# A change to a kernel

A Trainium2 kernel in raw Bass. Each change is traced through the code before it is run; then its result is given, and at the end why.

## The inputs

From the reference program:

~~~python
D_MODEL = 1024
BATCH = 1
SEQ = 256
DEPTH = 1
PLE_DIM = 256
EPS = 1e-6
GLA_HEADS = 4
GLA_DK = D_MODEL // 2 // GLA_HEADS
GLA_DV = D_MODEL // GLA_HEADS
GLA_RANK = 16
GLA_TAU = 16.0
GLA_CHUNK = 64
GLA_QK_W = GLA_HEADS * GLA_DK
GLA_V_W = GLA_HEADS * GLA_DV
ATT_GROUPS = ((128, 1), (512, 4), (2048, 16))
ATT_HEADS_PER_GROUP = 4
ATT_HEAD_DIM = 128
N_ATT_GROUPS = len(ATT_GROUPS)
N_ATT_HEADS = N_ATT_GROUPS * ATT_HEADS_PER_GROUP
ATT_W = ATT_HEADS_PER_GROUP * ATT_HEAD_DIM
ATT_BLOCK = 128
REL_BUCKETS = 32
REL_MAX_DIST = 2048
D_FF = 4 * D_MODEL
NEG_INF = -1e30
SPLIT_SIZES = (GLA_QK_W, GLA_QK_W, GLA_V_W, GLA_V_W, GLA_RANK,
               N_ATT_GROUPS * 3 * ATT_W, 2 * D_MODEL)
IN_COLS = sum(SPLIT_SIZES)
DEPTH_2 = 2
CHUNK = 64
N_MIXERS = 2
N_CONV_LAYERS = (DEPTH_2 + 1) // 2
N_MLA_LAYERS = DEPTH_2 // 2
D_FF_2 = 2816
FFN_RES_WEIGHT = 0.5
CONV_WIDTH = 31
N_HEADS = 8
QK_NOPE = 128
QK_ROPE = 64
V_HEAD = 128
Q_LORA = 512
KV_LORA = 256
Q_BLOCK = 128
def setup_inputs(seed=0):
    out = dict(first_inputs(seed))
    for name, value in second_inputs(seed + 1).items():
        if name != "x":
            out[name + "_2"] = value
    return out
def setup_inputs(seed=0):
    import zlib
    import numpy as np
    out = dict(_drawn_inputs(seed))
    spreads = {}
    factors = {'ln1': 3.483,
     'b_a': 3.555,
     'gla_gn': 7.559,
     'ln2': 3.054,
     'ln3': 54.508,
     'ffn_norm1_2': 5.117,
     'mix_norm_2': 4.343,
     'ffn_norm2_2': 5.973,
     'conv_norm_2': 4.15,
     'mla_q_norm_2': 8.0,
     'mla_kv_norm_2': 8.0,
     'final_norm_2': 8.084}
    for name, (base, spread) in spreads.items():
        noise = np.random.default_rng([zlib.crc32(name.encode()), seed]).standard_normal(out[name].shape)
        drawn = base * np.exp(spread * noise) if base else spread * noise
        out[name] = __import__('jax').numpy.asarray(drawn.astype(out[name].dtype))
    for name, factor in factors.items():
        out[name] = (out[name] * factor).astype(out[name].dtype)
    return out
~~~

## The kernel

This version passes the check below. Parts that the changes do not touch are left out, as marked.

~~~python
from contextlib import ExitStack
import numpy as np
import concourse.bass as bass
from concourse import mybir
F32 = mybir.dt.float32
F32R = mybir.dt.float32r
BF16 = mybir.dt.bfloat16
I32 = mybir.dt.int32
ACT = mybir.ActivationFunctionType
ALU = mybir.AluOpType
AX_X = mybir.AxisListType.X
P = 128
D = 1024
T = 256
NT = T // P
NC = D // P
EPS = 1e-6
W = 256
RING = 8
ROUND_AHEAD = 5
REST_AHEAD = 4
PLE = 256
GLA_H, GLA_DK, GLA_DV, GLA_RANK, GLA_CHUNK = 4, 128, 256, 16, 64
GLA_QK, GLA_V = GLA_H * GLA_DK, GLA_H * GLA_DV
ATT_GROUPS = ((128, 1), (512, 4), (2048, 16))
ATT_G, ATT_H, HD = 3, 4, 128
ATT_W = ATT_H * HD
REL_BUCKETS, REL_MAX_DIST = 32, 2048
NEG = -1e30
FF1, FF2 = 4 * D, 2816
CONV_W = 31
# ... lines 32 to 34 left out
BIAS_N = 384
# ... lines 36 to 39 left out
GAINS = (("ln1", 8), ("ln2", 8), ("ln3", 8), ("gla_gn", 8), ("ln_f", 8), ("ffn_norm1_2", 16),
         ("mix_norm_2", 16), ("ffn_norm2_2", 16), ("conv_norm_2", 8), ("mla_q_norm_2", 4),
         ("mla_kv_norm_2", 2), ("final_norm_2", 8))
GAIN_AT, _n = {}, 0
for _name, _c in GAINS:
    GAIN_AT[_name] = _n
    _n += _c
GAIN_N = _n
COPIES = [(h, q) for h in range(4) for q in range(4)]
COPIES_ACT, COPIES_DVE, COPIES_POOL = COPIES[0:5], COPIES[5:12], COPIES[12:16]
SILENT = ("conv", "ffn1_up0", )
# ... lines 51 to 58 stand in the diff
    out = np.zeros((REL_BUCKETS + 1, ATT_G, BIAS_N), np.float32)
    exact = REL_BUCKETS // 2
    for g, (win, dil) in enumerate(ATT_GROUPS):
        for j in range(BIAS_N):
# ... lines 63 to 84 left out
class Phase:
    def __init__(self, name, src, groups, kns, moving, evac, layout="F", width=W, loop=None):
        self.name, self.src, self.groups, self.kns = name, src, groups, kns
# ... lines 88 to 97 left out
    def halves(self, g):
# ... lines 99 to 101 left out
def program(nc, a, out):
    with ExitStack() as ctx:
        def sb(name, shape, dt=F32):
            return ctx.enter_context(nc.sbuf_tensor(name, shape, dt))
        def sem(name):
            return ctx.enter_context(nc.semaphore(name))
        guard = nc.sbuf_tensor("plain", [P, 64, T], F32)
        plain = guard.__enter__()
# ... lines 110 to 115 left out
        xa = sb("xa", [P, NC, 2, T], F32R)
        x = sb("x", [P, NC, T])
        extra = sb("extra", [P, 12, T])
        val = sb("val", [P, 2, T])
        lohalf = sb("lohalf", [P, 2, 2, T])
        t1 = sb("t1", [P, 2, T])
# ... lines 122 to 127 stand in the diff
        rstd2 = sb("rstd2", [P, T])
        root_tok = sb("root_tok", [P, NT])
        half_tok = sb("half_tok", [P, NT])
        sum_tok = sb("sum_tok", [P, NT, 4])
        rstd_tok = sb("rstd_tok", [P, NT])
        ident = sb("ident", [P, P])
        ones = sb("ones", [P, P])
        tri = sb("tri", [P, P])
        flip = sb("flip", [P, P])
        gain = sb("gain", [P, GAIN_N])
        taps = sb("taps", [P, 2 * P])
        quad = sb("quad", [P, 32])
        ropec = sb("ropec", [P, 1 + P])
        cos = sb("cos", [P, T])
        sin = sb("sin", [P, T])
        consts = sb("consts", [P, 3])
        gain_both = sb("gain_both", [P, NC])
        gain_sq = sb("gain_sq", [P, NC])
        blast = sb("blast", [P, 16])
# ... lines 147 to 150 left out
        wa2 = sbias[0:GLA_RANK + 1, 1, 0:2, :].rearrange("p a b -> p (a b)")
        ha = sbias[0:32, 1, 2, :]
        stat = sb("stat", [P, 24])
        gain_rows = logit[0:GAIN_N, 0:P]
        dw_rows = sbias[:, 0, 0, :]
        relrow = t1[0:REL_BUCKETS + 1, 0, 0:ATT_G * ATT_H]
        onehot = probT[0:REL_BUCKETS + 1, :]
        posi = t1[:, 1, :].bitcast(I32)
        bias_dram = nc.dram_tensor("bias_rows", (ATT_G, ATT_H, BIAS_N), F32, kind="Internal").ap()
        ps = ctx.enter_context(nc.psum_tensor("ps", [P, 2, 2, 512], F32))
        misc = ctx.enter_context(nc.psum_tensor("misc", [P, 4, 512], F32))
        misc_flat = misc[:, :, :].rearrange("p a b -> p (a b)")
        def units(u, n=1):
            return plain[:, u:u + n, :] if u < 64 else extra[:, u - 64:u - 64 + n, :]
        def unit(u):
            return units(u)[:, 0, :]
        def flat(u, n=1):
            return plain[:, u:u + n, :].rearrange("p a b -> p (a b)")
        def bcast(ap, n):
            return ap.unsqueeze(1).to_broadcast([P, n, ap.shape[-1]])
        relout = flat(56, 5)[0:ATT_H, 0:ATT_G * BIAS_N]
        def rows(ap):
            return ap.rearrange("(k p) n -> p k n", p=P)
        def cols(ap, at=0, width=W):
# ... lines 175 to 186 left out
        w_in = a["w_in"][0]
# ... lines 188 to 266 left out
        after = {"w_out": "mlp1", "mlp2": "w_pg", "pw2": "ffn2_up0", "ffn1_down0": "pw1", "ffn2_down0": "ffn1_up1",
                 "ffn1_down1": "mla_a", "w_o": "ffn2_up1"}
# ... lines 269 to 310 left out
        s_rows = sem("s_rows")
        s_setup = sem("s_setup")
# ... lines 313 to 334 left out
        ready = sem("ready")
        gate_in = sem("gate_in")
        gate_out = sem("gate_out")
        new_x = sem("new_x")
        squared = sem("squared")
        summed = sem("summed")
        norm_sum = sem("norm_sum")
        norm_root = sem("norm_root")
# ... lines 343 to 348 stand in the diff
        s_pe = sem("s_pe")
        s_dv = sem("s_dv")
        s_ac = sem("s_ac")
        order = {"pe": {}, "dv": {}, "ac": {}}
        def name_steps(engine, names):
            for n in names:
# ... lines 355 to 372 stand in the diff
        def pe_did(e, n):
            e.wait_ge(s_pe, order["pe"][n])
        def dv_did(e, n):
            e.wait_ge(s_dv, order["dv"][n])
        def ac_did(e, n):
            e.wait_ge(s_ac, order["ac"][n])
        def locate(s):
            return blocks[s]
# ... lines 381 to 400 stand in the diff
                    sp.dma_start(gain_row, a["final_norm_2"].partition_broadcast(P)).then_inc(s_gain_row, 16)
                if s0 >= RING:
                    sp.wait_ge(used, lin(s0 - RING + 1, RING, i))
# ... lines 404 to 409 left out
                for c, n, src in pieces:
                    sp.dma_start(raw[:, s0 % RING, 0:kn, 1, c:c + n], src).then_inc(raw_landed[s0 % RING], 16)
# ... lines 412 to 422 left out
            for h in range(2):
                for t in range(NT):
                    sp.wait_ge(scaled_act if t else scaled_dve, h + 1)
                    sp.dma_start(out[0][t * P:(t + 1) * P, h * D // 2:(h + 1) * D // 2],
                                 out_tok[:, t, h * D // 2:(h + 1) * D // 2]).then_inc(s_out, 16)
            sp.wait_ge(s_out, 16 * 4)
# ... lines 429 to 433 left out
        def _(pe):
            mm = nc.tensor.matmul
            def product_group(p, g, i, per, first):
# ... lines 437 to 440 left out
                for j, kn in enumerate(p.kns):
# ... lines 442 to 444 left out
                    for kk in range(kn):
# ... lines 446 to 450 left out
                        for c in range(p.width // P):
# ... lines 452 to 456 left out
                            if p.halves(g):
                                still, both = (wh, mov) if F else (mh, wboth)
                                mm(o, still, both.rearrange("p h t -> p (h t)"), start=st, stop=False,
                                   skip_group_check=True)
                                still, moves = (wl, mh) if F else (ml, wh)
                                last = mm(o[:, T:2 * T], still, moves, start=False, stop=en, skip_group_check=True)
                            else:
                                terms = [(wh, mh), (wh, ml), (wl, mh)] if F else [(mh, wh), (ml, wh), (mh, wl)]
                                for n, (still, moves) in enumerate(terms):
                                    last = mm(o[:, 0:T], still, moves, start=st and n == 0, stop=en and n == 2,
                                              skip_group_check=True)
# ... lines 468 to 480 left out
            def norm_sum_step(name, width=2, token=False):
# ... lines 482 to 485 left out
                for c in range(2):
                    last = mm(misc[:, 3, 0:T], ones[:, :], acc[:, c, :], start=(c == 0), stop=(c == 1),
                              skip_group_check=True)
                if token:
                    for t in range(NT):
                        for c in range(2):
                            last = mm(misc[:, 3, T + t:T + t + 1], acc[:, c, t * P:(t + 1) * P], ones[:, 0:1],
                                      start=False, stop=(c == 1), skip_group_check=True)
# ... lines 494 to 522 stand in the diff
                    last.then_inc(s_pe, 1)
                if k == "cum":
                    dv_did(pe, "log")
                    for h in range(GLA_H):
# ... lines 527 to 530 left out
                    last.then_inc(s_pe, 1)
                if k == "scores":
# ... lines 533 to 538 left out
                    last.then_inc(s_pe, 1)
# ... lines 540 to 543 left out
                    last.then_inc(s_pe, 1)
                if k in ("upd0", "upd2"):
                    ac_did(pe, "ktok")
                    dv_did(pe, "attn")
                    for n in range(2) if k == "upd0" else (2,):
# ... lines 549 to 551 left out
                        for h in range(GLA_H):
                            at = (n % 2) * 1024 + h * GLA_DV
                            last = mm(misc_flat[:, at:at + GLA_DV],
                                      flat(40, 4)[r:r + GLA_CHUNK, (h * NT + t) * P:(h * NT + t + 1) * P],
                                      plain[r:r + GLA_CHUNK, 8 + 2 * h + t, :],
                                      start=True, stop=True, skip_group_check=True)
# ... lines 558 to 583 stand in the diff
                if step == "qk":
                    o0, o1 = logit_banks(ng, par)
                    for g in range(ng):
                        for t, o in ((0, o0[:, g * P:(g + 1) * P]), (1, o1[:, g * T:(g + 1) * T])):
# ... lines 588 to 591 left out
                            if masked:
                                last = mm(o[:, t * P:(t + 1) * P], mask[:, 0, :], mask[:, 1, :], start=False, stop=True,
                                          skip_group_check=True)
                    last.then_inc(s_pe, 1)
                if step == "pT":
# ... lines 597 to 601 left out
                    last.then_inc(s_pe, 1)
                if step == "pv":
                    ac_did(pe, f"{name}.pT")
                    o = misc[:, 3, 0:T] if ng > 1 else ps[:, 0, par % 2, 0:T]
                    for g in range(ng):
                        mm(o[:, 0:P], value(g, 0), p0[:, g * P:(g + 1) * P], start=(g == 0), stop=False,
                           skip_group_check=True)
# ... lines 609 to 613 left out
                    last.then_inc(s_pe, 1)
# ... lines 615 to 635 left out
            def rope_turns():
# ... lines 637 to 642 left out
                mm(misc[:, 2, 0:T], ropec[:, 1:1 + P], plain[:, 6, :], start=True, stop=True).then_inc(s_pe, 1)
            def mla_head(h, step):
# ... lines 645 to 648 left out
                if step == "pv":
                    if h < 2:
                        pe.wait_ge(kept, by["ukv_v"].kept0 + 4)
                    else:
                        pe.wait_ge(ready, by["w_o"].ready + h - 1)
# ... lines 654 to 659 left out
            def tokens_of_x(t):
                if t == 0:
                    pe.wait_ge(new_x, new_x_at["ffn2_up1"] + 4)
                for k in range(NC):
                    last = transpose_to(misc_flat[:, t * D + k * P:t * D + (k + 1) * P], x[:, k, t * P:(t + 1) * P])
                last.then_inc(s_pe, 1)
            for p in phases:
                for groups, turns in p.segments():
# ... lines 668 to 672 left out
                    for g in groups:
# ... lines 674 to 679 left out
                            rope_turns()
                        if g == 0 and p.name in norm_at:
                            norm_sum_step(norm_at[p.name], token=p.name in ("ha", "ffn2_up1"))
                        if p.name == "ffn2_up1" and g in (18, 19):
# ... lines 684 to 689 stand in the diff
                            att_head(g // 2 - 1 if g else 3, "pv")
                        if p.name == "gates":
                            att_head(g // 2, "pT" if g % 2 else "qk")
                        if p.name == "w_pg" and g == 2:
# ... lines 694 to 698 left out
                            last.then_inc(s_pe, 1)
                        if p.name == "w_pg" and g == 3:
# ... lines 701 to 703 left out
                            last.then_inc(s_pe, 1)
# ... lines 705 to 721 left out
        def _(act):
            act_fn = nc.scalar.activation
            mine = [0]
            def step(ins):
                mine[0] += 1
                ins.then_inc(actq, 1)
                act.wait_ge(actq, mine[0])
            sides = [0]
            def settle():
                sides[0] += 1
                act.wait_ge(s_ac, sides[0])
            def round_block(p, g, j, s0, i):
                slot, kn = s0 % RING, p.kns[j]
                act.wait_ge(raw_landed[slot], lin(landed[s0], 16, i))
                nc.scalar.copy(wsplit[:, slot, 0:kn, 0, 0:p.width], raw[:, slot, 0:kn, 1, 0:p.width]
                               ).then_inc(hi_done, 1)
# ... lines 738 to 759 left out
            def square_pair(name, c, src):
                q = pairs[name][0] + c
                if name == "conv":
                    pe_did(act, f"conv{c}")
                else:
                    act.wait_ge(new_x, new_x_at[name] + (0 if name in SILENT else c + 1))
                if q >= 2:
                    act.wait_ge(summed, q - 1)
                if name == "ln_f":
                    for k in range(2):
                        last = act_fn(sq[:, q % 2, k, :], src[:, k, :], ACT.Square,
                                      scale=gain_sq[:, 2 * c + k:2 * c + k + 1])
                    last.then_inc(squared, 1)
                else:
                    act_fn(sq[:, q % 2, :, :], src, ACT.Square).then_inc(squared, 1)
# ... lines 775 to 784 left out
            def evacuate(p, g, i, per):
# ... lines 786 to 788 left out
                if kind == "func":
                    n = p.gate0 + g
                    act.wait_ge(gate_in, n + 1)
                    act_fn(units(p.evac[2] + 2 * g, 2), t1[:, :, :], p.evac[1]).then_inc(gate_out, 1)
# ... lines 793 to 799 left out
                if kind == "out":
                    for t in range(NT):
                        act.wait_ge(new_tok, 2 * g + t + 1)
                        act_fn(sq[:, g % 2, t, :], x_tok[:, t, g * W:(g + 1) * W], ACT.Square,
                               accum_out=sum_tok[:, t, g:g + 1]).then_inc(squared_tok, 1)
                if kind == "keep_sq":
                    square_pair("cq" if g < 2 else "ckv", g % 2, units(2 * g, 2))
            def gla_step(k):
                if k == "z":
                    dv_did(act, "abs")
                    step(act_fn(flat(28, 4), flat(28, 4), ACT.Exp, scale=-1.0))
                    nc.scalar.activation(flat(28, 4), flat(28, 4), ACT.Ln, bias=1.0).then_inc(s_ac, 1)
                    settle()
                if k == "cum":
                    dv_did(act, "b")
                    act_fn(flat(40, 4), flat(36, 4), ACT.Exp)
                    act_fn(flat(44, 4), flat(36, 4), ACT.Exp, scale=-1.0).then_inc(s_ac, 1)
# ... lines 817 to 819 left out
                    act_fn(flat(48, 4), flat(48, 4), ACT.Exp).then_inc(s_ac, 1)
                    settle()
                if k == "scores":
                    pe_did(act, "koutT")
                    dv_did(act, "gla_in")
                    nc.scalar.copy(flat(40, 4), misc_flat[:, 1024:2048]).then_inc(s_ac, 1)
# ... lines 826 to 836 stand in the diff
                l0, l1, p0, p1, st = softmax_places(ng, par)
                if what == "exp":
                    dv_did(act, f"{name}.max")
                    o0, o1 = logit_banks(ng, par) if ng == 1 else (l0, l1)
                    act_fn(l0, o0, ACT.Exp, bias=st[:, 2:3], accum_out=st[:, 4:5])
                    act_fn(l1, o1, ACT.Exp, bias=st[:, 3:4], accum_out=st[:, 5:6]).then_inc(s_ac, 1)
                    settle()
                if what == "pT":
                    pe_did(act, f"{name}.pT")
                    o0, o1 = probT_banks(ng, par)
# ... lines 847 to 861 stand in the diff
                        with act.Fori(0, turns) as i:
                            for g in groups:
                                for j in range(len(p.kns)):
                                    ahead(p, g, j, i)
                                evacuate(p, g, i, len(groups))
                        continue
                    for g in groups:
# ... lines 869 to 872 left out
                        if p.name == "ffn2_up1" and g in (19, 20):
                            t = g - 19
                            pe_did(act, f"xtok{t}")
                            nc.scalar.copy(x_tok[:, t, :], misc_flat[:, t * D:(t + 1) * D]).then_inc(s_ac, 1)
                        if p.name == "w_pg" and g == 0:
                            dv_did(act, "lnf_gain")
                            act_fn(gain_sq[:, :], gain_sq[:, :], ACT.Sqrt, bias=consts[:, 0:1]).then_inc(s_ac, 1)
# ... lines 880 to 884 left out
                        if (p.name == "gates" and g % 2 == 0 and g) or (p.name == "y_gla" and g == 0):
                            attend(f"att{g // 2 - 1 if g else 3}", ATT_G, "pT")
                        if p.name == "pw1" and g in (2, 4, 6):
                            shift_copies(g // 2 - 1)
# ... lines 889 to 894 stand in the diff
                            attend(f"mla{g}", 1, "exp", g)
                        if p.name == "ffn1_up0" and g < 2:
                            for c in (2 * g, 2 * g + 1):
                                square_pair("ffn1_up0", c, x[:, 2 * c:2 * c + 2, :])
                        if p.name == "pw1" and g in (4, 6):
                            square_pair("conv", g // 2 - 2, misc[:, g // 2 - 2, :].rearrange("p (k t) -> p k t", k=2))
                if p.name == "pw1":
# ... lines 902 to 905 left out
                    for i in range(4):
                        dv_did(act, f"convn{i}")
                        for c in (2 * i, 2 * i + 1):
                            at = GAIN_AT["conv_norm_2"] + c
                            last = act_fn(plain[:, c, :], plain[:, c, :], ACT.Silu, scale=gain[:, at:at + 1])
                        last.then_inc(s_ac, 1)
# ... lines 912 to 920 left out
            act_fn(root_tok[:, :], half_tok[:, :], ACT.Sqrt, bias=consts[:, 0:1], scale=1.0 / D).then_inc(s_ac, 1)
            dv_did(act, "out")
            for h in range(2):
                part = out_tok[:, 1, h * D // 2:(h + 1) * D // 2]
                act_fn(part, part, ACT.Copy, scale=rstd_tok[:, 1:2]).then_inc(scaled_act, 1)
        @block.vector
        def _(v):
            vec = nc.vector
            TT, TS, STT = vec.tensor_tensor, vec.tensor_scalar, vec.scalar_tensor_tensor
            mine = [0]
            loop = [None, 0]
            halves = [0, 0]
            def step(ins):
                mine[0] += 1
                ins.then_inc(dve, 1)
                v.wait_ge(dve, lin(mine[0], loop[1], loop[0]))
            def done(name, ins):
                ins.then_inc(s_dv, 1)
                v.wait_ge(s_dv, order["dv"][name])
            def keep(p, g, ins):
                ins.then_inc(kept, 1)
                v.wait_ge(kept, p.kept0 + g + 1)
            def rest_block(p, g, j, s0, i):
                slot, kn = s0 % RING, p.kns[j]
                v.wait_ge(hi_done, lin(s0 + 1, RING, i))
                TT(wsplit[:, slot, 0:kn, 1, 0:p.width], raw[:, slot, 0:kn, 1, 0:p.width],
                   wsplit[:, slot, 0:kn, 0, 0:p.width].bitcast(F32), ALU.subtract).then_inc(lo_done, 1)
            def ahead(p, g, j, i):
                s = p.block(g, j) + REST_AHEAD
                if i is None:
                    if s < len(blocks):
                        rest_block(*locate(s), s, None)
                else:
# ... lines 954 to 966 stand in the diff
            def split(dst, src, n):
                step(vec.tensor_copy(dst[:, :, 0, :], src))
                TT(dst[:, :, 1, :], src, dst[:, :, 0, :].bitcast(F32), ALU.subtract).then_inc(ready, n)
                halves[0] += n
            def norm_step(name, dst=rstd, token=False):
# ... lines 972 to 974 left out
                vec.reciprocal(dst[:, :], root[:, :]).then_inc(norm_read, 1)
                v.wait_ge(norm_read, norms[name] + 1)
            def evacuate(p, g, i, per):
                kind, nch, G = p.evac[0], p.width // P, p.group0 + g
                r2 = bcast(rstd[:, :], nch)
                total = ps[:, G % 2, 0:nch, 0:T]
                def taken():
                    if not p.halves(g):
                        v.sem_inc(val_done, 1)
                if p.halves(g):
                    v.wait_ge(lohalf_done, lin(p.low0 + g + 1, per, i))
                    after_split()
                    TT(val[:, :, :], total, lohalf[:, G % 2, :, :], ALU.add).then_inc(val_done, 1)
# ... lines 988 to 995 left out
                if kind == "keep":
                    r = rstd2 if p.name in ("ukv_nope",) else rstd
                    scale = p.evac[2] if len(p.evac) > 2 else 1.0
# ... lines 999 to 1001 left out
                if kind == "keep_sq":
                    name, c = ("cq" if g < 2 else "ckv"), g % 2
                    TT(units(2 * g, 2), total, r2, ALU.mult).then_inc(new_x, 1)
                    v.wait_ge(new_x, new_x_at[name] + c + 1)
# ... lines 1006 to 1111 left out
            def gla_step(k):
# ... lines 1113 to 1143 left out
                    done("st0", vec.tensor_copy(flat(52, 4), misc_flat[:, 0:1024]))
                if k == "upd2":
                    for n in (1, 2):
                        pe_did(v, f"upd{n}")
                        for h in range(GLA_H):
                            at = (n % 2) * 1024 + h * GLA_DV
                            ins = STT(plain[:, 52 + n * 4 + h, :], plain[:, 48 + n * 4 + h, :],
# ... lines 1151 to 1171 stand in the diff
                        done("og", ins)
            def attend(name, ng, what, dst=None, par=0):
                l0, l1, _, _, st = softmax_places(ng, par)
                if what == "max":
# ... lines 1176 to 1199 left out
            def rope():
                for n in range(2):
# ... lines 1202 to 1206 left out
                    ins = TT(q, q, t1[:, :, :], ALU.add)
                    if n == 0:
                        step(ins)
                done("rope_q", ins)
                pe_did(v, "rope_k")
# ... lines 1212 to 1250 stand in the diff
                    split(parts[:, 18:22, :, :], units(20, 4), 4)
                if p.name == "pw1":
                    v.wait_ge(used, p.block0)
                for groups, turns in p.segments():
# ... lines 1255 to 1270 left out
                    for g in groups:
# ... lines 1272 to 1296 left out
                                attend(f"mla{g}", 1, "max", par=g)
                            if 1 <= g < 3:
                                attend(f"mla{g - 1}", 1, "norm", par=g - 1)
# ... lines 1300 to 1307 stand in the diff
                            if h == 3:
                                split(parts[:, 24:28, :, :], units(60, 4), 4)
                if p.name == "pw1":
# ... lines 1311 to 1333 left out
            for h in range(2):
                part = out_tok[:, 0, h * D // 2:(h + 1) * D // 2]
                TS(part, part, rstd_tok[:, 0:1], None, ALU.mult).then_inc(scaled_dve, 1)
        @block.gpsimd
        def _(pl):
            gp = nc.gpsimd
            mine = [0]
            def step(ins):
                mine[0] += 1
                ins.then_inc(pool, 1)
                pl.wait_ge(pool, mine[0])
# ... lines 1345 to 1350 stand in the diff
            step(gp.memset(relrow[REL_BUCKETS:REL_BUCKETS + 1, :], 1.0))
            step(gp.memset(consts[:, 0:1], EPS))
            for n, value in ((0, 1.0), (1, NEG)):
# ... lines 1354 to 1367 left out
            gp.memset(ones[:, :], 1.0).then_inc(const_ready, 1)
            def shift_copies(n):
# ... lines 1370 to 1375 left out
                pl.wait_ge(copied_pool, n + 1)
# ... lines 1377 to 1381 left out
            for name, (q0, n) in pairs.items():
                if name == "mlp1":
# ... lines 1384 to 1386 left out
                    pl.wait_ge(s_rel, 16)
# ... lines 1388 to 1439 left out
TWO_PI = 6.283185307179586
MAGIC = 12582912.0
PI_A = 6.28125
PI_B = float(np.float32(round((TWO_PI - PI_A) * 2 ** 18) / 2 ** 18))
PI_C = float(np.float32(TWO_PI - PI_A - PI_B))
# ... lines 1445 to 1467 left out
~~~

## The check

Each version is built for the chip and then run in the instruction-level simulator with its race detector on. The run must end, and the outputs must be finite and agree with the reference within bounds. A version can fail by a data race, a semaphore race, a deadlock, NaN or inf, wrong values, a read of memory that it has not written, or a refusal by the build. The simulator fills memory that was never written with NaN and refuses most reads of bytes that still belong to an earlier tile. The race detector takes semaphore waits and drains, with what follows from them, as order. Queue order serves between TensorE's matmuls and transposes, except in the row-tile case below; on another engine it does not order a compute instruction's write after an earlier compute instruction's read, whatever the distance. It also counts as data races, when nothing orders them, two engines on one PSUM bank and 32-partition quadrant, reads included; two matmuls from different row tiles of one tiling mode into one bank and quadrant; and two Pool instructions in which different Q7 cores both read or both write the same 16 partitions, the cores being counted from each operand's start partition. A wait on an engine's compute instruction covers its earlier compute instructions. Most reads of SBUF or PSUM bytes last written under another tensor's name are refused, padding included.

## Change 1, to the kernel above

~~~diff
--- before.py
+++ after.py
@@ -51,8 +51,7 @@
 ATT_AT = {2: (64, 68, 72), 0: (32, 36, 44), 1: (40, 48, 56)}
 GLA_AT = {("gla_k", 0): "z", ("gla_k", 1): "log", ("gla_v", 0): "cum", ("gla_v", 1): "q'", ("gla_v", 2): "kdec",
           ("gla_v", 3): "scores", ("att_q2", 0): "upd0", ("att_q2", 1): "upd2", ("att_k2", 0): "o",
-          ("att_k2", 1): "osq", ("att_v2", 0): "osum", ("att_v2", 1): "r0", ("hr", 0): "r1", ("hr", 1): "r2",
-          ("hr", 2): "r3", ("att_q0", 0): "og0", ("att_q0", 1): "og1"}
+          ("att_k2", 1): "on0", ("att_v2", 0): "on1", ("att_v2", 1): "oT", ("att_q0", 0): "og0", ("att_q0", 1): "og1"}
 WIDE = (["gla_q", "gla_k", "gla_v", "mlp1", "mlp2"] + [f"att_{w}{g}" for w in "qkv" for g in range(3)]
         + [f"ffn{n}_{w}{i}" for n in (1, 2) for w in ("up", "down") for i in range(2)])
 def bias_table():
@@ -122,6 +121,7 @@
         work = sb("work", [P, 5, T])
         t2, gated = work[:, 0:2, :], work[:, 2:4, :]
         sq = sb("sq", [P, 2, 2, T])
+        gained = sb("gained", [P, 2, T])
         acc = sb("acc", [P, 2, T])
         root = sb("root", [P, T])
         rstd = sb("rstd", [P, T])
@@ -343,6 +343,7 @@
         norm_read = sem("norm_read")
         kept = sem("kept")
         const_ready = sem("const_ready")
+        ident_ready = sem("ident_ready")
         dve = sem("dve")
         actq = sem("actq")
         pool = sem("pool")
@@ -355,18 +356,18 @@
                 order[engine][n] = len(order[engine]) + 1
         def heads(*stages):
             return [f"mla{i - late}.{name}" for i in range(MLA_H + 4) for name, late in stages if 0 <= i - late < MLA_H]
-        name_steps("pe", ["gainT", "rel"] + [f"xT{c}" for c in range(4)]
-                   + ["z", "cum", "scores", "koutT", "upd0", "upd1", "upd2", "o", "osum", "att0.qk"]
+        name_steps("pe", ["gainT"] + [f"xT{c}" for c in range(4)]
+                   + ["rel", "z", "cum", "scores", "koutT", "upd0", "upd1", "upd2", "o", "oT", "att0.qk"]
                    + [n for h in range(3) for n in (f"att{h}.pT", f"att{h}.pv", f"att{h + 1}.qk")]
                    + ["att3.pT", "att3.pv", "pT", "tapsT", "conv0", "conv1", "conv2", "conv3", "rope_q0", "rope_q1", "rope_k"]
                    + heads(("qk", 0), ("pT", 2), ("pv", 3)) + ["xtok0", "xtok1"])
-        name_steps("dv", ["gain", "rel", "trig", "setup", "z", "abs", "log", "b", "blast", "gla_in", "attn"]
-                   + ["st0", "st1", "st2", "osq", "og"]
+        name_steps("dv", ["gain", "rel", "z", "abs", "log", "b", "blast", "gla_in", "attn"]
+                   + ["st0", "st1", "st2", "trig", "on0", "on1", "setup", "og"]
                    + [f"att{h}.{s}" for h in range(ATT_H) for s in ("max", "norm", "o")]
                    + ["lnf_gain", "ple_free", "taps", "lnf0", "lnf1", "lnf2", "lnf3", "glu0", "glu1", "glu2", "glu3"] + [f"convn{i}" for i in range(4)]
                    + ["rope_q", "rope_k"]
                    + heads(("max", 0), ("norm", 1)) + ["outsum", "out"])
-        name_steps("ac", ["trig", "log", "expb", "expd", "ktok", "o", "oroot"]
+        name_steps("ac", ["log", "expb", "expd", "ktok", "o", "oroot", "trig"]
                    + [f"att{h}.{s}" for h in range(ATT_H) for s in ("exp", "pT")]
                    + ["lnf_gain"] + ["conv0", "conv1", "conv2", "conv3"] + heads(("exp", 0), ("pT", 2))
                    + ["xtok0", "xtok1", "outroot"])
@@ -381,20 +382,8 @@
         block = ctx.enter_context(nc.Block())
         @block.sync
         def _(sp):
-            at = 0
-            for name, n in GAINS:
-                v = a[name]
-                v = v if len(v.shape) == 1 else v.rearrange("a n -> (a n)")
-                sp.dma_start(gain_rows[at:at + n, :], v.rearrange("(c p) -> c p", p=P)).then_inc(s_rows, 16)
-                at += n
             sp.dma_start(flat(0, 8).rearrange("p (t n) -> p t n", t=NT),
                          a["x"][0].rearrange("(t p) n -> p t n", p=P)).then_inc(s_x, 16)
-            sp.dma_start(ropec[:, :], a["rope_c"]).then_inc(s_setup, 16)
-            sp.dma_start(posi, a["positions_2"][0].partition_broadcast(P)).then_inc(s_setup, 16)
-            sp.dma_start(onehot, a["bias_c"].rearrange("b g j -> b (g j)")).then_inc(s_setup, 16)
-            sp.dma_start(relrow[0:REL_BUCKETS, :], a["rel_bias"]).then_inc(s_setup, 16)
-            sp.dma_start(wa2[0:GLA_RANK, :], a["w_a2"][0]).then_inc(s_setup, 16)
-            sp.dma_start(wa2[GLA_RANK:GLA_RANK + 1, :], a["b_a"]).then_inc(s_setup, 16)
             def load(p, g, j, s0, i, per):
                 if p.name == "w_o" and g == 3 and j == 0:
                     sp.wait_ge(used, by["uq_nope"].block0)
@@ -494,29 +483,30 @@
                 last.then_inc(norm_sum, 1)
             def transpose_to(dst, src, n=P):
                 return nc.tensor.transpose(dst, src, ident[0:n, 0:n])
-            pe.wait_ge(const_ready, 1)
+            pe.wait_ge(ident_ready, 1)
             pe.wait_ge(s_rows, 16 * len(GAINS))
             transpose_to(ps[:, 0, 0, 0:GAIN_N], gain_rows, GAIN_N).then_inc(s_pe, 1)
-            pe.wait_ge(s_setup, 16 * 6)
-            for g in range(ATT_G):
-                last = mm(ps[0:ATT_H, 1, g % 2, 0:BIAS_N] if g < 2 else misc[0:ATT_H, 3, 0:BIAS_N],
-                          relrow[:, g * ATT_H:(g + 1) * ATT_H], onehot[:, g * BIAS_N:(g + 1) * BIAS_N],
-                          start=True, stop=True)
-            last.then_inc(s_pe, 1)
             pe.wait_ge(s_x, 16)
             xrow = flat(0, 8).rearrange("p (t n) -> p t n", t=NT)
             for q in range(4):
-                if q == 3:
-                    dv_did(pe, "rel")
                 for c in range(2):
                     for t in range(NT):
                         k = 2 * q + c
                         last = transpose_to(misc[:, q, c * T + t * P:c * T + (t + 1) * P],
                                             xrow[:, t, k * P:(k + 1) * P])
                 last.then_inc(s_pe, 1)
+            pe.wait_ge(const_ready, 1)
+            def relative_bias():
+                pe.wait_ge(s_setup, 16 * 6)
+                for g in range(ATT_G):
+                    last = mm(misc[0:ATT_H, g, 0:BIAS_N],
+                              relrow[:, g * ATT_H:(g + 1) * ATT_H], onehot[:, g * BIAS_N:(g + 1) * BIAS_N],
+                              start=True, stop=True)
+                last.then_inc(s_pe, 1)
             def gla_step(k):
                 if k == "z":
                     pe.wait_ge(kept, 1)
+                    dv_did(pe, "rel")
                     for t in range(NT):
                         last = mm(misc[:, t, :], ha[0:GLA_RANK + 1, t * P:(t + 1) * P], wa2,
                                   start=True, stop=True)
@@ -558,26 +548,25 @@
                         last.then_inc(s_pe, 1)
                 if k == "o":
                     dv_did(pe, "st2")
+                    for t in range(NT):
+                        for h in range(GLA_H):
+                            at = t * D + h * GLA_DV
+                            mm(misc_flat[:, at:at + GLA_DV], flat(44, 4)[:, (h * NT + t) * P:(h * NT + t + 1) * P],
+                               plain[:, 8 + 2 * h + t, :], start=True, stop=False, skip_group_check=True)
+                            for n in range(max(1, 2 * t), 2 * t + 2):
+                                r = (n % 2) * GLA_CHUNK
+                                last = mm(misc_flat[r:r + GLA_CHUNK, at:at + GLA_DV],
+                                          plain[:, h, n * GLA_CHUNK:(n + 1) * GLA_CHUNK],
+                                          plain[:, 52 + (n - 1) * GLA_H + h, :],
+                                          start=False, stop=True, skip_group_check=True)
+                    last.then_inc(s_pe, 1)
+                if k == "oT":
+                    dv_did(pe, "on1")
                     for h in range(GLA_H):
                         for vh in range(2):
-                            c = 2 * h + vh
-                            o = misc_flat[:, c * T:(c + 1) * T]
                             for t in range(NT):
-                                mm(o[:, t * P:(t + 1) * P], plain[:, 8 + 2 * h + t, vh * P:(vh + 1) * P],
-                                   flat(44, 4)[:, (h * NT + t) * P:(h * NT + t + 1) * P],
-                                   start=(t == 0), stop=False, skip_group_check=True)
-                            for n in range(1, 4):
-                                last = mm(o[:, n * GLA_CHUNK:(n + 1) * GLA_CHUNK],
-                                          plain[:, 52 + (n - 1) * GLA_H + h, vh * P:(vh + 1) * P],
-                                          plain[:, h, n * GLA_CHUNK:(n + 1) * GLA_CHUNK],
-                                          start=False, stop=(n == 3), skip_group_check=True)
-                    last.then_inc(s_pe, 1)
-                if k == "osum":
-                    dv_did(pe, "osq")
-                    for h in range(GLA_H):
-                        for vh in range(2):
-                            last = mm(misc_flat[:, h * T:(h + 1) * T], ones[:, :], plain[:, 2 * h + vh, :],
-                                      start=(vh == 0), stop=(vh == 1), skip_group_check=True)
+                                at = (2 * h + vh) * T + t * P
+                                last = transpose_to(misc_flat[:, at:at + P], unit(24 + 4 * t + h)[:, vh * P:(vh + 1) * P])
                     last.then_inc(s_pe, 1)
             def attend(name, step, ng, qk, value, masked=False, par=0):
                 l0, l1, p0, p1, _ = softmax_places(ng, par)
@@ -684,6 +673,8 @@
                             tokens_of_x(g - 18)
                         if p.name == "ffn1_up0" and g == 18:
                             norm_sum_step("ffn1_up0")
+                        if p.name == "gla_q" and g == 0:
+                            relative_bias()
                         if (p.name, g) in GLA_AT:
                             gla_step(GLA_AT[p.name, g])
                         if (p.name == "gates" and g % 2 == 0 and g) or (p.name == "y_gla" and g == 0):
@@ -826,11 +817,12 @@
                     settle()
                 if k == "o":
                     pe_did(act, "o")
-                    nc.scalar.copy(flat(24, 8), misc_flat[:, :]).then_inc(s_ac, 1)
+                    for n in range(8):
+                        last = act_fn(unit(n), misc_flat[:, n * GLA_DV:(n + 1) * GLA_DV], ACT.Square,
+                                      accum_out=stat[:, n:n + 1])
+                    last.then_inc(s_ac, 1)
                     settle()
-                if k == "osum":
-                    pe_did(act, "osum")
-                    act_fn(flat(8, 4), misc_flat[:, 0:1024], ACT.Sqrt, bias=consts[:, 0:1], scale=1.0 / GLA_DV
+                    act_fn(stat[:, 8:16], stat[:, 0:8], ACT.Sqrt, bias=consts[:, 0:1], scale=1.0 / GLA_DV
                            ).then_inc(s_ac, 1)
                     settle()
             def attend(name, ng, what, par=0):
@@ -847,15 +839,32 @@
                     nc.scalar.copy(p0, o0)
                     nc.scalar.copy(p1, o1).then_inc(s_ac, 1)
                     settle()
-            for s in range(ROUND_AHEAD):
-                round_block(*locate(s), s, None)
+            at = 0
+            for name, n in GAINS:
+                v = a[name]
+                v = v if len(v.shape) == 1 else v.rearrange("a n -> (a n)")
+                act.dma_start(gain_rows[at:at + n, :], v.rearrange("(c p) -> c p", p=P)).then_inc(s_rows, 16)
+                at += n
+            act.dma_start(wa2[0:GLA_RANK, :], a["w_a2"][0]).then_inc(s_setup, 16)
+            act.dma_start(wa2[GLA_RANK:GLA_RANK + 1, :], a["b_a"]).then_inc(s_setup, 16)
+            act.dma_start(relrow[0:REL_BUCKETS, :], a["rel_bias"]).then_inc(s_setup, 16)
+            act.dma_start(onehot, a["bias_c"].rearrange("b g j -> b (g j)")).then_inc(s_setup, 16)
+            act.dma_start(ropec[:, :], a["rope_c"]).then_inc(s_setup, 16)
+            act.dma_start(posi, a["positions_2"][0].partition_broadcast(P)).then_inc(s_setup, 16)
+            for c in range(4):
+                pe_did(act, f"xT{c}")
+                nc.scalar.copy(x[:, 2 * c:2 * c + 2, :], misc[:, c, :].rearrange("p (k t) -> p k t", k=2)
+                               ).then_inc(new_x, 1)
+            for c in range(4):
+                round_block(*locate(c), c, None)
+                square_pair("w_in", c, x[:, 2 * c:2 * c + 2, :])
+            round_block(*locate(4), 4, None)
             act.wait_ge(const_ready, 1)
-            for c in range(4):
-                square_pair("w_in", c, x[:, 2 * c:2 * c + 2, :])
-            dv_did(act, "trig")
-            act_fn(sin[:, :], root[:, :], ACT.Sin, scale=0.5)
-            act_fn(cos[:, :], rstd[:, :], ACT.Sin, scale=-0.5, bias=consts[:, 1:2]).then_inc(s_ac, 1)
-            settle()
+            def angles():
+                dv_did(act, "trig")
+                act_fn(sin[:, :], gained[:, 0, :], ACT.Sin, scale=0.5)
+                act_fn(cos[:, :], gained[:, 1, :], ACT.Sin, scale=-0.5, bias=consts[:, 1:2]).then_inc(s_ac, 1)
+                settle()
             for p in phases:
                 for groups, turns in p.segments():
                     if turns is not None:
@@ -889,6 +898,8 @@
                         evacuate(p, g, None, 0)
                         if (p.name, g) in GLA_AT:
                             gla_step(GLA_AT[p.name, g])
+                        if p.name == "att_k2" and g == 1:
+                            angles()
                         if p.name == "mla_a" and g == 2:
                             norm_step("cq", Q_LORA)
                         if p.name == "ukv_v" and g < 3:
@@ -954,13 +965,11 @@
                     o = g * len(p.kns) + j + REST_AHEAD
                     rest_block(p, o // len(p.kns), o % len(p.kns), s, i)
             def split_gained(dst, src, at, n, gain=gain):
+                after_split()
                 for c in range(n):
-                    ins = TS(dst[:, c, 0, :], src[:, c, :], gain[:, at + c:at + c + 1], None, ALU.mult)
+                    ins = TS(gained[:, c, :], src[:, c, :], gain[:, at + c:at + c + 1], None, ALU.mult)
                 step(ins)
-                for c in range(n):
-                    STT(dst[:, c, 1, :], src[:, c, :], gain[:, at + c:at + c + 1], dst[:, c, 0, :].bitcast(F32),
-                        ALU.mult, ALU.subtract).then_inc(ready, 1)
-                halves[0] += n
+                split(dst, gained[:, :, :], n)
             def after_split():
                 if halves[0]:
                     v.wait_ge(ready, lin(halves[0], halves[1], loop[0]))
@@ -1151,21 +1160,23 @@
                                       blast[:, h * 4 + n:h * 4 + n + 1], misc_flat[:, at:at + GLA_DV],
                                       ALU.mult, ALU.add)
                         done(f"st{n}", ins)
-                if k == "osq":
-                    ac_did(v, "o")
-                    done("osq", TT(flat(0, 8), flat(24, 8), flat(24, 8), ALU.mult))
-                if k in ("r0", "r1", "r2", "r3"):
-                    h = int(k[1])
-                    if h == 0:
+                if k in ("on0", "on1"):
+                    t = int(k[2])
+                    if t == 0:
                         ac_did(v, "oroot")
-                    step(vec.reciprocal(unit(8 + h), unit(8 + h)))
-                    step(TT(units(24 + 2 * h, 2), units(24 + 2 * h, 2), bcast(unit(8 + h), 2), ALU.mult))
+                        step(vec.reciprocal(stat[:, 16:24], stat[:, 8:16]))
+                    for h in range(GLA_H):
+                        n = 4 * t + h
+                        ins = TS(unit(24 + n), misc_flat[:, n * GLA_DV:(n + 1) * GLA_DV], stat[:, 16 + n:17 + n], None,
+                                 ALU.mult)
+                    done(k, ins)
                 if k in ("og0", "og1"):
                     if k == "og0":
                         v.wait_ge(gate_out, by["hr"].gate0 + 4)
+                        pe_did(v, "oT")
                     for c in range(4) if k == "og0" else range(4, NC):
                         at = GAIN_AT["gla_gn"] + c
-                        ins = STT(unit(16 + c), unit(24 + c), gain[:, at:at + 1], unit(16 + c), ALU.mult, ALU.mult)
+                        ins = STT(unit(16 + c), misc_flat[:, c * T:(c + 1) * T], gain[:, at:at + 1], unit(16 + c), ALU.mult, ALU.mult)
                     if k == "og0":
                         step(ins)
                     else:
@@ -1212,39 +1223,40 @@
                 step(TT(t1[:, 0, :], misc[:, 2, 0:T], sin[:, :], ALU.mult))
                 step(TT(plain[:, 6, :], plain[:, 6, :], cos[:, :], ALU.mult))
                 done("rope_k", TT(plain[:, 6, :], plain[:, 6, :], t1[:, 0, :], ALU.add))
-            v.wait_ge(const_ready, 1)
             pe_did(v, "gainT")
             done("gain", vec.tensor_copy(gain[:, :], ps[:, 0, 0, 0:GAIN_N]))
-            pe_did(v, "rel")
-            vec.tensor_copy(relout[:, 0:BIAS_N], ps[0:ATT_H, 1, 0, 0:BIAS_N])
-            vec.tensor_copy(relout[:, BIAS_N:2 * BIAS_N], ps[0:ATT_H, 1, 1, 0:BIAS_N])
-            done("rel", vec.tensor_copy(relout[:, 2 * BIAS_N:3 * BIAS_N], misc[0:ATT_H, 3, 0:BIAS_N]))
             for c in range(4):
-                pe_did(v, f"xT{c}")
-                vec.tensor_copy(x[:, 2 * c:2 * c + 2, :], misc[:, c, :].rearrange("p (k t) -> p k t", k=2)
-                                ).then_inc(new_x, 1)
                 v.wait_ge(new_x, c + 1)
-                split_gained(xa[:, 2 * c:2 * c + 2, :, :], x[:, 2 * c:2 * c + 2, :], GAIN_AT["ln1"] + 2 * c, 2)
-                if c == 0:
-                    for s in range(3):
+                split_gained(xa[:, 2 * c:2 * c + 2, :, :], x[:, 2 * c:2 * c + 2, :],
+                             GAIN_AT["ln1"] + 2 * c, 2)
+                if c == 1:
+                    for s in range(2):
                         rest_block(*locate(s), s, None)
-            for s in range(3, REST_AHEAD):
+            for s in range(2, REST_AHEAD):
                 rest_block(*locate(s), s, None)
-            ang, turn = val[:, 0, :], val[:, 1, :]
-            v.wait_ge(s_setup, 16 * 6)
-            step(vec.tensor_copy(ang, posi))
-            step(TS(ang, ang, ropec[:, 0:1], None, ALU.mult))
-            step(TS(turn, ang, 1.0 / TWO_PI, MAGIC, ALU.mult, ALU.add))
-            step(TS(turn, turn, MAGIC, None, ALU.subtract))
-            step(STT(ang, turn, -PI_A, ang, ALU.mult, ALU.add))
-            step(STT(ang, turn, -PI_B, ang, ALU.mult, ALU.add))
-            step(STT(root[:, :], turn, -PI_C, ang, ALU.mult, ALU.add))
-            done("trig", STT(rstd[:, :], root[:, :], -1.0, root[:, :], ALU.mult, ALU.max))
-            ac_did(v, "trig")
-            step(STT(turn, sin[:, :], 2.0, cos[:, :], ALU.mult, ALU.mult))
-            step(TT(ang, sin[:, :], sin[:, :], ALU.mult))
-            step(TS(cos[:, :], ang, -2.0, 1.0, ALU.mult, ALU.add))
-            done("setup", vec.tensor_copy(sin[:, :], turn))
+            def relative_bias():
+                pe_did(v, "rel")
+                for g in range(ATT_G):
+                    ins = vec.tensor_copy(relout[:, g * BIAS_N:(g + 1) * BIAS_N], misc[0:ATT_H, g, 0:BIAS_N])
+                done("rel", ins)
+            def angles():
+                ang, turn = val[:, 0, :], val[:, 1, :]
+                v.wait_ge(s_setup, 16 * 6)
+                step(vec.tensor_copy(ang, posi))
+                step(TS(ang, ang, ropec[:, 0:1], None, ALU.mult))
+                step(TS(turn, ang, 1.0 / TWO_PI, MAGIC, ALU.mult, ALU.add))
+                step(TS(turn, turn, MAGIC, None, ALU.subtract))
+                step(STT(ang, turn, -PI_A, ang, ALU.mult, ALU.add))
+                step(STT(ang, turn, -PI_B, ang, ALU.mult, ALU.add))
+                step(STT(gained[:, 0, :], turn, -PI_C, ang, ALU.mult, ALU.add))
+                done("trig", STT(gained[:, 1, :], gained[:, 0, :], -1.0, gained[:, 0, :], ALU.mult, ALU.max))
+            def sine_and_cosine():
+                ang, turn = val[:, 0, :], val[:, 1, :]
+                ac_did(v, "trig")
+                step(STT(turn, sin[:, :], 2.0, cos[:, :], ALU.mult, ALU.mult))
+                step(TT(ang, sin[:, :], sin[:, :], ALU.mult))
+                step(TS(cos[:, :], ang, -2.0, 1.0, ALU.mult, ALU.add))
+                done("setup", vec.tensor_copy(sin[:, :], turn))
             for p in phases:
                 if p.name == "y_gla":
                     split(parts[:, 12:16, :, :], units(16, 4), 4)
@@ -1300,8 +1312,14 @@
                         evacuate(p, g, None, 0)
                         if p.name == "ukv_nope" and g == 1:
                             rope()
+                        if p.name == "gla_q" and g == 0:
+                            relative_bias()
                         if (p.name, g) in GLA_AT:
                             gla_step(GLA_AT[p.name, g])
+                        if p.name == "att_k2" and g == 0:
+                            angles()
+                        if p.name == "att_v2" and g == 0:
+                            sine_and_cosine()
                         if (p.name == "gates" and g % 2 == 0 and g) or (p.name == "y_gla" and g == 0):
                             h = g // 2 - 1 if g else 3
                             attend(f"att{h}", ATT_G, "o", plain[:, 60 + h, :])
@@ -1345,6 +1363,7 @@
             step(gp.memset(ident[:, :], 0.0))
             step(gp.affine_select(out=ident[:, :], in_=ident[:, :], compare_op=ALU.not_equal, fill=1.0, base=0,
                                   pattern=[[-1, P]], channel_multiplier=1))
+            pl.sem_inc(ident_ready, 1)
             step(gp.memset(flip[:, :], 0.0))
             step(gp.affine_select(out=flip[:, :], in_=flip[:, :], compare_op=ALU.not_equal, fill=1.0,
                                   base=1 - P, pattern=[[1, P]], channel_multiplier=1))
~~~

### Trace

1. Hunks in order.
   - `GLA_AT`: osq/osum/r0..r3 go; on0, on1, oT come.
   - New `gained` [P,2,T] (2 KiB per partition) and semaphore `ident_ready`.
   - `name_steps` is reordered for pe, dv and ac.
   - SP loses 18 small DMAs; ACT issues them.
   - PE: waits `ident_ready` first; rel moves into gla_q g=0, in misc banks 0-2.
   - PE "o" becomes token-major in misc; new "oT" transposes back.
   - ACT: Square with `accum_out` into `stat`, then Sqrt; xT copies move to ACT; `angles` moves to att_k2 g=1.
   - DVE: `split_gained` goes through `gained`; on0/on1; og reads misc; rel and the angle work move.
   - Pool: `pl.sem_inc(ident_ready, 1)`.

2. Do the named steps match issue order?
   - PE: gainT, xT0..3, then rel (gla_q 0), z (gla_k 0), ..., o (att_k2 0), oT (att_v2 1), att0.qk at gates. This matches.
   - DVE: gain, rel, z, ..., st2 (att_q2 1), trig (att_k2 0), on0 (att_k2 1), on1 and then setup (att_v2 0, `gla_step` before `sine_and_cosine`), og. This matches.
   - ACT: o and oroot both in step "o" (att_k2 0), trig at att_k2 1. This matches. Each `s_ac` increment in "o" has its `settle()`, so `sides` stays in step.

3. Start-up: can the first waits close a cycle? PE gainT needs `ident_ready` and `s_rows` 16*12 = 192, from 12 ACT DMAs. xT needs `s_x`. ACT waits xT0..3, then rounds block 0 and squares pair 0. At q = 2 it waits `summed` 1, from Pool after `squared` 1. DVE's c = 1 needs `hi_done` 2, which ACT reaches with no DVE wait. The printed lines hold no cycle.

4. Is `ident` finished at `ident_ready`? Both instructions that make it are inside `step`, and `pl.wait_ge(pool, mine[0])` precedes the `sem_inc`. `ones`, relrow row 32 and the masks are reached only after PE's later `pe.wait_ge(const_ready, 1)`. DVE lost its own const wait, but its early work reads only `gain`, `x`, `raw` and `wsplit`. This closes.

5. misc at start: xT writes banks 0-3 and ACT copies each bank after `pe_did`. rel later writes banks 0-2. PE reaches gla_q after products whose inputs need `ready`; DVE raises that after `v.wait_ge(new_x, c + 1)`, c to 3, so all four ACT reads are done. The gain read of ps precedes the splits on DVE through `done("gain")`. Bank 3 carries the norm sums and rel no longer uses it. DVE reads banks 0-2, and PE's z, which writes banks 0-1, has `dv_did(pe, "rel")`. `new_x` gets four ACT increments; DVE increments come only after its wait for 4, so no wait can be met by a mixture.

6. `split_gained`: `after_split()` orders the earlier TT read of `gained` before the new TS writes. The second TS carries the step, whose wait covers the first. `split` raises `ready` by n = 2 and `halves` by 2, the same sums as two single increments, so the PE thresholds keep their totals. Could a hidden caller pass n above 2? The printed call passes 2; the others are left out.

7. relrow and `posi` share t1, and `posi` is now read as late as att_k2 g=0. Is t1 written before? The printed writers are the "func" gates (hr, afterwards) and rope (much later); the GLA lines left out show nothing either way. `onehot` in probT is read by rel, well before att0's softmax. relout in units 56-60 is written at gla_q, while st1 writes 56-59 at att_q2 1. The DMA out of relout and its order against st1 stand in lines left out, so no verdict can rest there.

8. PE "o", t = 0, h = 0: at = 0; the first matmul writes 128 tokens by 256 columns with start. Only n = 1 follows, r = 64, onto partitions 64-127 with q' columns 64-127 and state unit 52+h. For t = 1: n = 2 at r = 0 with unit 56+h, n = 3 at r = 64 with unit 60+h. Last case, h = 3: at = 1792, ending at 2048. Heads 0 and 1 share a bank: does head 1's start damage head 0? Head 0's adds are all issued before it, and the Trainium skill's PSUM page says `first_mm` clears bits, not data. K is 128 throughout, so there is one row tile and only column tiles differ. The operands are swapped from the old form consistently, giving token by dv.

9. ACT Square dumps into units 0-7 after `pe_did(act, "o")`, so q' in 0-3 is no longer being read; PE "o" itself waited st2. Columns n = 4t + h of `stat` are sums over 256 dv, and Sqrt scales by 1/GLA_DV with EPS. DVE waits oroot, steps the reciprocal into 16:24, then multiplies `misc_flat[:, n*256:]` with column 16+n. Numerically this is the old norm. ACT's reads end before DVE's begin, so no bank is shared.

10. oT: unit 24+4t+h halves vh go to (2h+vh)*256 + t*128, the feature-major layout og expects with c = 2h+vh. PE waits on1, after all DVE and transitively ACT reads of misc. og has `pe_did(v, "oT")`; its STT has one PSUM tensor input, which the PSUM page allows. misc must now survive until og1 at att_q0 1. The next printed misc writer is att0.qk at gates; by then PE has passed products whose ps slots and operands depend on later DVE evacuations, which follow `done("og")`. Units 24-31 have no printed new writer other than on1 between on0 and oT.

11. Angles: `val` is written after att_k2 g=0 was evacuated, with that reader waited in `keep`. Each dependent line is a `step`. The write to `gained` follows many `after_split()` waits in wide evacuations. ACT reads `gained` after trig, and DVE waits `ac_did(v, "trig")` before any later `split_gained`. `turn` and `ang` are rebuilt in `sine_and_cosine`, so val's reuse by att_k2 g=1 costs nothing. ACT's wait is for work DVE issues one group earlier: no cycle.

12. Space: `gained` adds 2 KiB; the total cannot be formed from what is printed.

13. Weighing: no fault follows from the printed lines. The riskiest new access is og's read of misc, held live across hr and closed by `pe_did(v, "oT")` and the later DVE-dependent products. The residual risk is the unprinted relout DMA and t1 use. The forecast is a pass.

Verdict before the run: it passes the check (chance of passing: 73 in 100).

### Result

The version passed the check. It also gave the right result on a Trainium2 chip.

## Why change 1 passed

A near version failed with a data race:

~~~text
PsumBankConflict: PSUM bank conflict (core 0): PE WRITE(misc) and the earlier DVE READ(misc) both use PSUM bank 4, partitions 0-31, and nothing orders them: the earlier instruction is DVE instruction #31 and engine PE is only synchronized with DVE instructions through #29.
Prior Instruction I-12146 : DVE TensorCopy wait:S[s_pe]>=6 out=[dt.float32@plain_set+14336:[[16384, 4], [1, 384]]] in=[dt.float32@misc_set:[[2048, 4], [1, 384]]] 
[cut]
~~~

From that version to this one:

~~~diff
--- before.py
+++ after.py
@@ -507,4 +507,5 @@
                 if k == "z":
                     pe.wait_ge(kept, 1)
+                    dv_did(pe, "rel")
                     for t in range(NT):
                         last = mm(misc[:, t, :], ha[0:GLA_RANK + 1, t * P:(t + 1) * P], wa2,
~~~

Moving the relative bias put its products in misc: `mm(misc[0:ATT_H, g, 0:BIAS_N]` fills misc banks 0 to 2, and DVE copies them to relout at gla_q. PE's step "z" then writes `misc[:, t, :]`, banks 0 and 1. Its older wait, `pe.wait_ge(kept, 1)`, is met by an earlier DVE instruction and says nothing of the relout copies. `dv_did(pe, "rel")` orders them.

The near version lacks exactly that line. Its message names DVE instruction #31, a TensorCopy waiting `s_pe` >= 6. "rel" is sixth in the new PE order (gainT, xT0 to xT3, rel), and the output starts at element 56 × 256 = 14336 of plain, where relout begins, so this is the copy for g = 0. Bank 4 is misc bank 0, since `ps` takes four banks first. PE was known to be past DVE #29 only. The part of the message shown does not name the PE instruction; the one added line, which removes the fault, stands just before the "z" matmuls, and the one with t = 0 writes that bank.

The rule comes from the message and the check: two engines on one bank and quadrant need an order, reads included. The Trainium skill's PSUM page says the chip raises a collision error when such a pair accesses the bank at the same time.

The trace in hindsight. The forecast was right. Step 5 decided it: it set the DVE reads of banks 0-2 against z's writes to banks 0-1 and quoted `dv_did(pe, "rel")`, the line the near version lacks. No step that the verdict rests on is false. Two details are loose: step 4's list of what DVE reads early leaves out `ps`, `gained` and `xa`, and step 7 calls the "func" gates printed writers of t1, while the printed line `act_fn(units(p.evac[2] + 2 * g, 2), t1[:, :, :], p.evac[1])` only reads it. Step 13 ranked og's read of misc as riskiest; the near version shows the z line was also a live risk. Steps 6, 7, 10, 11 and 12 leaned partly on left-out lines: other callers of `split_gained`, the relout DMA and t1 writers, hidden misc or unit writers, the `val` readers, and the space total. The pass settles those doubts for the simulator, and the chip run gave the right result.

To carry over. When a product moves to another PSUM bank, list the next matmul that writes that bank and check that its wait covers the evacuating copy, not just an earlier instruction of the same engine.
